# A change to a kernel

A Trainium2 kernel in raw Bass. Each change is traced through the code before it is run; then its result is given, and at the end why.

## The inputs

From the reference program:

~~~python
D_MODEL = 1024
BATCH = 1
SEQ = 256
DEPTH = 1
HEAD_DIM = 64
N_Q_HEADS = 8
N_KV_HEADS = 2
Q_GROUP = N_Q_HEADS // N_KV_HEADS
Q_WIDTH = N_Q_HEADS * HEAD_DIM
KV_WIDTH = N_KV_HEADS * HEAD_DIM
AXIS_DIM = HEAD_DIM // 2
ROPE_THETA = 10000.0
Q_BLOCK = 128
GRID_W = 64
LRU_WIDTH = D_MODEL
LRU_BLOCKS = 16
LRU_BLOCK_W = LRU_WIDTH // LRU_BLOCKS
CONV_WIDTH = 4
CONV_PAD = (1, 2)
RG_C = 8.0
N_BRANCHES = 2
IN_WIDTH = Q_WIDTH + 2 * KV_WIDTH + 2 * LRU_WIDTH + N_BRANCHES * D_MODEL
SPLITS = (Q_WIDTH, Q_WIDTH + KV_WIDTH, Q_WIDTH + 2 * KV_WIDTH,
          Q_WIDTH + 2 * KV_WIDTH + LRU_WIDTH, Q_WIDTH + 2 * KV_WIDTH + 2 * LRU_WIDTH)
N_EXPERTS = 32
TOP_K = 4
D_FF = D_MODEL
SWIGLU_LIMIT = 7.0
SWIGLU_ALPHA = 1.702
DISPATCH_BLOCK = 256
NORM_EPS = 1e-6
kernel_name = 'hybrid_gqa_rglru_moe_encoder'
_drawn_inputs = setup_inputs
def setup_inputs(seed: int = 0) -> dict:
    key = jax.random.key(seed)
    ks = jax.random.split(key, 24)
    f32 = jnp.float32
    nrm = lambda k, shape, fan_in: jax.random.normal(k, shape, f32) * (fan_in ** -0.5)
    small = lambda k, shape: 0.01 * jax.random.normal(k, shape, f32)
    gain = lambda k, shape: 1.0 + 0.05 * jax.random.normal(k, shape, f32)
    u = jax.random.uniform(ks[13], (DEPTH, 2, LRU_WIDTH), f32, 0.9, 0.999)
    s = u ** (1.0 / RG_C)
    lru_lambda = jnp.log(s) - jnp.log1p(-s)
    return {
        'x': jax.random.normal(ks[0], (BATCH, SEQ, D_MODEL), f32),
        'norm1_g': gain(ks[1], (DEPTH, D_MODEL)),
        'w_in': nrm(ks[2], (DEPTH, D_MODEL, IN_WIDTH), D_MODEL),
        'b_in': small(ks[3], (DEPTH, IN_WIDTH)),
        'q_norm_g': gain(ks[4], (DEPTH, HEAD_DIM)),
        'k_norm_g': gain(ks[5], (DEPTH, HEAD_DIM)),
        'conv_w': nrm(ks[6], (DEPTH, CONV_WIDTH, LRU_WIDTH), CONV_WIDTH),
        'conv_b': small(ks[7], (DEPTH, LRU_WIDTH)),
        'lru_wa': nrm(ks[8], (DEPTH, 2, LRU_BLOCKS, LRU_BLOCK_W, LRU_BLOCK_W), LRU_BLOCK_W),
        'lru_ba': small(ks[9], (DEPTH, 2, LRU_BLOCKS, LRU_BLOCK_W)),
        'lru_wi': nrm(ks[10], (DEPTH, 2, LRU_BLOCKS, LRU_BLOCK_W, LRU_BLOCK_W), LRU_BLOCK_W),
        'lru_bi': small(ks[11], (DEPTH, 2, LRU_BLOCKS, LRU_BLOCK_W)),
        'lru_lambda': lru_lambda,
        'w_attn_o': nrm(ks[14], (DEPTH, Q_WIDTH, D_MODEL), Q_WIDTH),
        'w_lru_o': nrm(ks[15], (DEPTH, LRU_WIDTH, D_MODEL), LRU_WIDTH),
        'w_out': nrm(ks[16], (DEPTH, D_MODEL, D_MODEL), D_MODEL),
        'norm2_g': gain(ks[17], (DEPTH, D_MODEL)),
        'w_router': nrm(ks[18], (DEPTH, D_MODEL, N_EXPERTS), D_MODEL),
        'b_router': small(ks[19], (DEPTH, N_EXPERTS)),
        'w_gu': nrm(ks[20], (DEPTH, N_EXPERTS, D_MODEL, 2 * D_FF), D_MODEL),
        'b_gu': small(ks[21], (DEPTH, N_EXPERTS, 2 * D_FF)),
        'w_down': nrm(ks[22], (DEPTH, N_EXPERTS, D_FF, D_MODEL), D_FF),
        'b_down': small(ks[23], (DEPTH, N_EXPERTS, D_MODEL)),
        'final_g': gain(ks[12], (D_MODEL,)),
    }
def setup_inputs(seed=0):
    import zlib
    import numpy as np
    out = dict(_drawn_inputs(seed))
    spreads = {}
    factors = {'q_norm_g': 3.595,
     'k_norm_g': 3.316,
     'lru_ba': 22.193,
     'lru_bi': 13.862,
     'b_gu': 8.0,
     'b_down': 8.0}
    for name, (base, spread) in spreads.items():
        noise = np.random.default_rng([zlib.crc32(name.encode()), seed]).standard_normal(out[name].shape)
        drawn = base * np.exp(spread * noise) if base else spread * noise
        out[name] = __import__('jax').numpy.asarray(drawn.astype(out[name].dtype))
    for name, factor in factors.items():
        out[name] = (out[name] * factor).astype(out[name].dtype)
    return out
~~~

## The kernel

This version passes the check below. Parts that the changes do not touch are left out, as marked.

~~~python
import numpy as np
import concourse.bass as bass
from concourse import mybir
from contextlib import ExitStack
P = 128
D = 1024
TOK = 256
T = TOK // P
KD = D // P
HD = 64
NQ, NKV = 8, 2
NH = NQ + NKV
QW, KVW = NQ * HD, NKV * HD
QKV = QW + 2 * KVW
GRID_W = 64
THETA = 10000.0
EPS = 1e-6
RG_C = 8.0
TAPS, PAD_L, PAD_R = 4, 1, 2
NE, TOPK = 32, 4
# ... lines 21 to 23 left out
CH = 4096
# ... lines 25 to 33 left out
C_G1, C_G2, C_BIN, C_CW, C_CB, C_LB, C_LAM, C_COS, C_SIN, C_BGU, C_WR = (
    0, 8, 16, 48, 80, 88, 120, 136, 264, 392, 904)
C_ALL = C_WR + KD * NE
def encoder_layer(nc, x, consts, squares, rows, pre, w_lru, w_gu, w_down, b_down, out):
    f32, f32r, bf16, i32, u32 = (mybir.dt.float32, mybir.dt.float32r, mybir.dt.bfloat16, mybir.dt.int32,
                                 mybir.dt.uint32)
    ALU, ACT, AX = mybir.AluOpType, mybir.ActivationFunctionType, mybir.AxisListType
    ctx = ExitStack()
    with ctx:
        def sb(name, shape, dt=f32):
            return ctx.enter_context(nc.sbuf_tensor(name, shape, dt))
        def sem(name):
            return ctx.enter_context(nc.semaphore(name))
# ... lines 47 to 64 left out
        qkv = late[:, KD * TOK:KD * TOK + T * QKV].rearrange("p (t w) -> p t w", t=T)
        attnT = qT
        kT = late[:, KD * TOK + T * QKV:].rearrange("p (a n) -> p a n", a=NKV)
        wrg = sb("wrg", [P, KD, NE])[:, :, :]
        tri = sb("tri", [P, 2, P], bf16)
# ... lines 70 to 76 stand in the diff
        brt = sb("brt", [P, NE])
        small = sb("small", [P, 256])
        ident, upper, ones, slotno = (sq[:, i, :] for i in range(4))
        hb = cst[:, C_BIN + 16:C_BIN + 32]
        gA = hn[:, :, :].rearrange("p t d -> p (t d)").rearrange("p (k n) -> p k n", k=KD)
        col = [0]
        def scratch(n):
            col[0] += n
# ... lines 85 to 91 stand in the diff
        lruR, lruI, lruA, lruE = (lru[:, 2048 * i:2048 * (i + 1)] for i in range(4))
        x2T = lruI.rearrange("p (t k n) -> p t k n", t=T, k=KD)
        rec_hi, rec_lo = kn(lru_r[:, 2048:4096]), kn(wide_r[:, KD * TOK:])
# ... lines 95 to 134 left out
        ps = ctx.enter_context(nc.psum_tensor("ps", [P, 8, BANK], f32))
        def half(bank, h):
            return ps[:, bank, h * TOK:(h + 1) * TOK]
        x_in, cst_in, tables_in, sq_in, bias_in, late_in, out_done_dma = (
            sem(n) for n in ("x_in", "cst_in", "tables_in", "sq_in", "bias_in", "late_in", "out_stored"))
        slot_full = [sem(f"slot_full{i}") for i in range(SLOTS)]
        extra_full = [sem(f"extra_full{i}") for i in range(2)]
        half_full = sem("half_full")
        router_in = sem("router_weights_in")
        lruw_in = sem("lru_weights_in")
        split_hi, split_lo = sem("chunk_high"), sem("chunk_low")
        h_hi, h_lo, rec_split, attn_split = (sem(n) for n in ("h_high", "h_low", "rec_split", "attn_split"))
        chunk_used = [sem(f"chunk_used{j}") for j in range(PER)]
        gu_done, dn_done = chunk_used[3], chunk_used[5]
        v_step, a_step = sem("v_step"), sem("a_step")
        sq_sum, var_inv, rstd_ok, normed = sem("sq_sum"), sem("var_inv"), sem("rstd_ok"), sem("normed")
        tposed, hT_v = sem("tposed"), sem("hT_v")
        group_done, group_read = sem("group_done"), sem("group_read")
        qkv_done, qkv_ok = sem("qkv_done"), sem("qkv_ok")
        conv_ok, conv_half = sem("conv_ok"), sem("conv_half")
        margins = sem("margins")
        gate_ps, gate_read, lru_x, lru_t, lru_w, lru_s, lru_unit = (
# ... lines 157 to 162 stand in the diff
            sem(n) for n in ("score_ps", "max_ok", "exp_ok", "prob_ok", "probT_ps", "probT_ok", "pv_ps", "attn_ok"))
        branch_ps, merged_ok, mixed_ps, x2_ok = sem("branch_ps"), sem("merged_ok"), sem("mixed"), sem("x2_ok")
        logit_ps, top_ok, ex_ok, mask_ok, rank_ps, gateT_ps, cols_ok, passes_ok, tri_ok = (
            sem(n) for n in ("logit_ps", "top_ok", "top_exp_ok", "mask_ok", "rank_ps", "gateT_ps",
                             "cols_ok", "passes_ok", "tri_ok"))
        sel_ok, xg_ps, xg_cp, xT_ps, xg_ok, gu_v, gu_a, tp_ps, tp_read, sgate_ok, sg_ps, sg_ok = (
            sem(n) for n in ("sel_ok", "xg_ps", "xg_copied", "xgT_ps", "xg_ok", "gu_copied_v", "gu_copied_a", "tp_ps",
                             "tp_read", "sel_gate_ok", "sgT_ps", "sgT_ok"))
        g_ok, sig_ok, u_ok, a1_ok, act_ok, out_ok, y_ok = (
            sem(n) for n in ("g_clamped", "sigmoid_ok", "u_clamped", "gated_ok", "act_ok", "out_ok", "y_ok"))
        fin_ok, zeros = sem("fin_ok"), sem("zeros_ok")
        mix_part = sem("mix_part")
        last_in = [sem(f"last_quarter_in{r}") for r in range(8)]
        last_out = sem("last_out_v")
        block = ctx.enter_context(nc.Block())
# ... lines 178 to 190 left out
        def extra_rows(x, r):
            return late[:, r * 2048:(r + 1) * 2048] if x == 0 else (pbuf, xr_flat)[r][:, 0:2048]
        def slot(s):
            return ring[s][:, :] if s < SLOTS - 1 else wide[:, :]
        CONSUMED = ([(group_done, 4), (group_done, 8), (qkv_done, T), (qkv_done, 2 * T)]
# ... lines 196 to 201 stand in the diff
        PLACE = [2 * (c % PAIRS) for c in range(PRE - 2)] + [LOWS, 2]
        def low(c):
            return ring_r[PLACE[c]][:, 0:WIDTH[c]]
# ... lines 205 to 218 left out
        def _(sp):
            for t in range(T):
                sp.dma_start(x_sb[:, t, :], x[t * P:(t + 1) * P, :]).then_inc(x_in, 16)
            def expert_load(k):
# ... lines 223 to 225 left out
                if i >= SLOTS:
                    n0, j0 = step_of(RING_CHUNKS[i - SLOTS])
                    sp.wait_ge(chunk_used[j0], n0 + 1 if j0 < 4 else n0 + AHEAD)
                else:
                    for freed in FREED.get(s, ()):
                        sp.wait_ge(*freed)
                if k == HALF:
                    half_load(slot(s)[:, 0:2048], k, 0, slot_full[s])
                else:
                    sp.dma_start(slot(s), expert_src(n if j < 4 else n - 1, j)).then_inc(slot_full[s], 16)
            def half_load(dst, k, r, full):
                n, j = step_of(k)
                sp.dma_start(dst, expert_src(n, j)[:, r * 2048:(r + 1) * 2048]).then_inc(full, 16)
            for c in range(PRE):
                if c == 13:
# ... lines 241 to 247 stand in the diff
                elif c >= PAIRS:
# ... lines 249 to 256 stand in the diff
                    sp.dma_start(cst[:, C_COS:C_WR], consts[:, C_COS:C_WR]).then_inc(tables_in, 16)
                    for h in range(2):
                        for b in range(2):
                            of, to = slice(64 * h, 64 * h + 64), slice(b, P, 2)
                            sp.dma_start(g2[to, 4 * h:4 * h + 4],
# ... lines 262 to 265 left out
                    sp.dma_start(ring[LOWS][:, KD * TOK:], w_lru[0]).then_inc(lruw_in, 16)
                if c == 6:
                    sp.wait_ge(gate_ps, 16)
                    sp.dma_start(ring[LOWS][:, KD * TOK:], w_lru[1]).then_inc(lruw_in, 16)
# ... lines 270 to 273 left out
            sp.dma_start(late[:, :], expert_src(n, j)).then_inc(extra_full[0], 16)
            for k in (4, 5):
                expert_load(k)
            sp.wait_ge(merged_ok, KD)
# ... lines 278 to 280 left out
            sp.wait_ge(x2_ok, 2 * T)
# ... lines 282 to 298 left out
            for j, (after, used) in enumerate(LAST_AFTER):
                sp.wait_ge(chunk_used[used], sp.snap(n_pass + after))
# ... lines 301 to 303 left out
            for n in range(2 * T):
                t, cols = n // 2, slice((n % 2) * BANK, (n % 2 + 1) * BANK)
                sp.wait_ge(fin_ok, n + 1)
                sp.dma_start(out[t * P:(t + 1) * P, cols], x_sb[:, t, cols]).then_inc(out_done_dma, 16)
            sp.wait_ge(out_done_dma, 16 * 2 * T)
        @block.scalar
        def _(act):
            act.dma_start(sq[:, :, :], squares).then_inc(sq_in, 16)
            act.dma_start(cst[:, 0:C_COS], consts[:, 0:C_COS]).then_inc(cst_in, 16)
            def sum_squares(junk, src, t):
                nc.scalar.activation(junk[:, t, :], src[:, t, :], ACT.Square,
                                     accum_out=ssum[:, t:t + 1]).then_inc(sq_sum, 1)
# ... lines 316 to 319 left out
                act.wait_ge(warm_ok, times)
                nc.scalar.activation(warm, warm, ACT.Sqrt).then_inc(warm_ok, 1)
            def split_high(c, parts=range(2)):
# ... lines 323 to 329 stand in the diff
                                         ACT.Copy).then_inc(split_hi, 1)
            def group(i):
                act.wait_ge(group_done, i + 1 if i < 4 else i // 2 * 2 + 2)
                src = half(4 + i, 0) if i < 4 else half(4 + (i // 2) % 2, i % 2)
                if i < 8:
# ... lines 335 to 337 left out
                    nc.scalar.activation(xr[:, i, PAD_L:PAD_L + TOK], src, ACT.Identity,
                                         bias=cst[:, C_BIN + i:C_BIN + i + 1]).then_inc(group_read, 1)
                elif i < 16:
                    nc.scalar.activation(gelu[:, i - 8, :], src, ACT.Identity,
                                         bias=cst[:, C_BIN + i:C_BIN + i + 1]).then_inc(group_read, 1)
                else:
# ... lines 344 to 346 left out
                    nc.scalar.activation(dst, src, ACT.Tanh, scale=0.5,
                                         bias=hb[:, i - 16:i - 15]).then_inc(group_read, 1)
            def lru_gates(u, blocks):
                if u == 1 and blocks[0] == 0:
                    act.wait_ge(lru_unit, 1)
                for c in blocks:
                    for m in range(4):
# ... lines 354 to 357 left out
                        nc.scalar.activation(dst, half(6 + (n % 4) // 2, n % 2), ACT.Tanh, scale=0.5,
                                             bias=cst[:, b:b + 1]).then_inc(gate_read, 1)
            def lru_decay(u, part):
                blocks = [((4 * d + c) * TOK, 8 * d + 4 * u + c) for d in range(2) for c in range(4)]
                if part == 0:
                    act.wait_ge(gate_read, 16 * (u + 1))
                    act.wait_ge(lam_ok, 1)
                if part == 0:
                    for o, k in blocks:
                        nc.scalar.activation(lruA[:, o:o + TOK], lruR[:, o:o + TOK], ACT.Exp, scale=lam_h[:, k:k + 1],
                                             bias=lam_h[:, k:k + 1]).then_inc(lru_x, 1)
                elif part == 1:
                    act.wait_ge(lru_x, 9 * u + 8)
                    nc.scalar.activation(lruE, lruA, ACT.Square).then_inc(lru_x, 1)
                else:
                    act.wait_ge(lru_x, 9 * (u + 1))
                    for o, k in blocks:
                        nc.scalar.activation(lruR[:, o:o + TOK], lruR[:, o:o + TOK], ACT.Tanh, scale=lam_h[:, k:k + 1],
                                             bias=lam_h[:, k:k + 1]).then_inc(lru_t, 1)
            def lru_root(u):
                act.wait_ge(lru_w, u + 1)
                nc.scalar.activation(lruE, lruE, ACT.Sqrt, scale=-0.25).then_inc(lru_s, 1)
            def copy_qk():
# ... lines 381 to 385 left out
                nc.scalar.activation(kT[:, :, :].rearrange("p a n -> p (a n)"), ps[:, 2, :], ACT.Copy).then_inc(qk_cp, 1)
# ... lines 387 to 394 left out
            nc.scalar.activation(lam_t[1], lam_t[0], ACT.Exp, scale=-1.0).then_inc(lam_e, 1)
# ... lines 396 to 398 left out
            for i in range(4, 8):
                group(i)
                if i == 5:
                    split_high(Q_CHUNK + 1)
            split_high(4)
            lru_gates(0, range(4))
            act.wait_ge(qk_inv, 1)
            nc.scalar.activation(qk_rstd, qk_rstd, ACT.Sqrt).then_inc(qk_rs, 1)
# ... lines 407 to 418 stand in the diff
            split_high(7)
# ... lines 420 to 447 stand in the diff
                    split_high(11)
            load_sqrt_table(2)
            for c in range(12, PRE):
                split_high(c)
            act.wait_ge(out_ok, 1 + AHEAD)
            act.dma_start(bdn, b_down).then_inc(late_in, 16)
            for t in range(T):
                act.wait_ge(x2_ok, 2 * t + 2)
                nc.scalar.activation(qT_flat, x2[:, t, :], ACT.Square, accum_out=ssum[:, t:t + 1]).then_inc(sq_sum, 1)
# ... lines 457 to 460 left out
            for t in range(T):
                act.wait_ge(top_ok, t + 1)
                nc.scalar.activation(ex4[:, t, :], top8[:, t, 0:TOPK], ACT.Exp, bias=nmax[:, t:t + 1],
                                     accum_out=esum[:, t:t + 1]).then_inc(ex_ok, 1)
            act.wait_ge(logit_ps, T)
            o = QKV + NH * HD
            act.dma_start(fin_g, rows[0:1, o + NE:o + NE + D].to_broadcast([P, D])).then_inc(late_in, 16)
# ... lines 468 to 472 left out
            def down_copy(n, i, bank=6, sides=range(2)):
                at_least(dn_done, n + 1 + AHEAD)
                rs = slice(64 * (i % 2), 64 * (i % 2) + 64)
# ... lines 476 to 500 left out
            for t in range(T):
                act.wait_ge(y_ok, 2 * t + 2)
                nc.scalar.activation(lruA[:, t * D:(t + 1) * D].rearrange("p (b n) -> p b n", b=2),
                                     ps[:, 2 * t:2 * t + 2, :], ACT.Square,
                                     accum_out=ssum[:, t:t + 1]).then_inc(sq_sum, 1)
                root(4 + t, slice(t, t + 1))
        @block.vector
        def _(dve):
            steps = [0]
            def link(ins):
                steps[0] += 1
                ins.then_inc(v_step, 1)
                dve.wait_ge(v_step, steps[0])
# ... lines 514 to 544 left out
            def split_high(c):
                dve.wait_ge(*landed(c))
                link(high_part(high(c), whole(c)))
            def split_low(c):
                if c not in CAST_V:
                    dve.wait_ge(split_hi, casts_before(c) + 2)
                low_part(low(c), whole(c), high(c)).then_inc(split_lo, 1)
            lam = cst[:, C_LAM:C_LAM + 16]
            link(nc.vector.tensor_scalar(lam_t[0], lam, -1.0, None, ALU.mult))
            nc.vector.tensor_tensor(lam_t[0], lam_t[0], lam, ALU.max).then_inc(lam_e, 1)
# ... lines 555 to 560 left out
            split_low(0)
            split_low(1)
            dve.wait_ge(lam_e, 2)
            link(nc.vector.tensor_scalar(lam_t[2], lam_t[1], 2.0, None, ALU.add))
# ... lines 565 to 579 stand in the diff
                    split_low(Q_CHUNK + 1)
                dve.wait_ge(group_read, c + 1)
                w = [cst[:, C_CW + 8 * j + c:C_CW + 8 * j + c + 1] for j in range(TAPS)]
                b = cst[:, C_CB + c:C_CB + c + 1]
                link(nc.vector.tensor_scalar(xc[:, c, :], xr[:, c, 0:TOK], w[0], b, ALU.mult, ALU.add))
                for j in range(1, TAPS):
                    ins = nc.vector.scalar_tensor_tensor(out=xc[:, c, :], in0=xr[:, c, j:j + TOK], scalar=w[j],
                                                         in1=xc[:, c, :], op0=ALU.mult, op1=ALU.add)
                    if j < TAPS - 1:
# ... lines 589 to 595 stand in the diff
                if n == T:
                    split_low(4)
                dve.wait_ge(qkv_done, n + 1)
                w = QW if part == 0 else 2 * KVW
                o = 0 if part == 0 else QW
                nc.vector.tensor_tensor(qkv[:, t, o:o + w], ps[:, 2 * t + part, 0:w], bqkv[:, o:o + w],
                                        ALU.add).then_inc(qkv_ok, 1)
            dve.wait_ge(qkv_ok, 2 * T)
            E2 = T * NH * HD
# ... lines 605 to 635 stand in the diff
                link(nc.vector.tensor_tensor(qk4[:, t], v2, v3, ALU.add))
            kd = k_twice.rearrange("p (t g r d) -> p t g r d", t=T, g=NKV, r=2)
            for t in range(T):
                ins = nc.vector.tensor_copy(
                    kd[:, t], qkv[:, t, QW:QW + KVW].rearrange("p (g d) -> p g d", g=NKV).unsqueeze(2)
                    .to_broadcast([P, NKV, 2, HD]))
                ins.then_inc(rot_ok, 1)
            rows = lambda b: b.rearrange("p (d c n) -> p d c n", d=2, c=4)
            def lru_input(u):
                dve.wait_ge(gate_read, 16 * (u + 1))
                for d in range(2):
                    link(nc.vector.scalar_tensor_tensor(out=rows(lruI)[:, d], in0=rows(lruI)[:, d], scalar=1.0,
                                                        in1=xc[:, 4 * u:4 * u + 4, :], op0=ALU.add, op1=ALU.mult))
            def lru_square(u):
                dve.wait_ge(lru_t, 8 * (u + 1))
                nc.vector.scalar_tensor_tensor(out=lruE, in0=lruE, scalar=1.0, in1=lruR, op0=ALU.add,
                                               op1=ALU.mult).then_inc(lru_w, 1)
            def lru_scaled(u):
                dve.wait_ge(lru_s, u + 1)
                link(nc.vector.tensor_tensor(lruI, lruI, lruE, ALU.mult))
            def lru_scan(u):
                for c in range(4):
                    for d in range(2):
                        a, b, h = rows(lruA)[:, d, c, :], rows(lruI)[:, d, c, :], rows(lruR)[:, d, c, :]
                        if d == 1:
                            a, b, h = a[:, ::-1], b[:, ::-1], h[:, ::-1]
                        nc.vector.tensor_tensor_scan(h, a, b, 0.0, ALU.mult, ALU.add).then_inc(v_step, 1)
                        steps[0] += 1
                dve.wait_ge(v_step, steps[0])
            def lru_sum(u):
                nc.vector.tensor_tensor(xc[:, 4 * u:4 * u + 4, :], rows(lruR)[:, 0], rows(lruR)[:, 1],
                                        ALU.add).then_inc(lru_unit, 1)
            def recurrent_branch():
                dve.wait_ge(lru_unit, 2)
                dve.wait_ge(gelu_ok, 1)
                nc.vector.tensor_tensor(xc, xc, gelu[:, :, :], ALU.mult).then_inc(lru_unit, 1)
            def recurrent_split():
                dve.wait_ge(lru_unit, 3)
                link(high_part(rec_hi, xc))
                low_part(rec_lo, xc, rec_hi).then_inc(rec_split, 1)
            lru_input(0)
            split_low(6)
            lru_square(0)
            lru_scaled(0)
            lru_scan(0)
            lru_sum(0)
            dve.wait_ge(qk_tp, 3)
            dve.wait_ge(router_in, 8 * 16)
# ... lines 684 to 734 stand in the diff
            split_low(11)
            for g in range(KD):
                o = (g % 2) * TOK
                dve.wait_ge(branch_ps, g + 1)
                nc.vector.scalar_tensor_tensor(out=m_a[:, o:o + TOK], in0=gA[:, g, :], scalar=1.0,
                                               in1=half(4 + g % 2, 0), op0=ALU.add, op1=ALU.mult)
# ... lines 741 to 757 left out
            def second_residual(n):
# ... lines 759 to 763 left out
                nc.vector.scalar_tensor_tensor(out=x2_cols(t, h), in0=as_cols(ps[:, n, :]), scalar=0.5,
                                               in1=as_cols(x_sb[:, t, h * BANK:(h + 1) * BANK]), op0=ALU.mult,
                                               op1=ALU.add).then_inc(x2_ok, 1)
# ... lines 767 to 784 left out
            def first_ranks(t):
# ... lines 786 to 788 left out
                link(nc.vector.tensor_scalar(rank_col[:, t, 0:NE], ranked[:, t, :], -FAR, None, ALU.add))
                nc.vector.tensor_scalar(sel_next[:, t, :], slotno[:, 0:CAP], rank_col[:, t, 0:1], rstd[:, t:t + 1],
                                        ALU.is_equal, ALU.mult).then_inc(sel_ok, 1)
            for n in range(3):
                second_residual(n)
# ... lines 794 to 800 stand in the diff
            top_experts(0)
            first_ranks(0)
            top_values(1)
# ... lines 804 to 810 left out
            nc.vector.tensor_reduce(gate, hotg.rearrange("p t k e -> p t e k"), AX.X, ALU.add).then_inc(mask_ok, 1)
# ... lines 812 to 826 left out
            nc.vector.tensor_scalar(passes[:, 1:2], rnd, float(NE), -float(UNROLL), ALU.mult, ALU.add).then_inc(passes_ok, 1)
# ... lines 828 to 842 left out
            def step(n, i, last=False):
# ... lines 844 to 860 left out
                if isinstance(n, int):
                    bias = cst[:, C_BGU + 16 * n:C_BGU + 16 * (n + 1)]
                else:
                    bias = cst[:, bass.ds(dve.snap((n & (NE - 1)) * 16) + C_BGU, 16)]
                nc.vector.tensor_tensor(gub.rearrange("p (j n) -> p j n", j=16),
                                        ps[:, 4:6, :].rearrange("p b (j n) -> p (b j) n", n=CAP),
                                        bias.unsqueeze(2).to_broadcast([P, 16, CAP]), ALU.add).then_inc(tp_read, 1)
# ... lines 868 to 872 left out
                nc.vector.scalar_tensor_tensor(out=gv[:, :, 1, :], in0=gv[:, :, 1, :], scalar=1.0, in1=gv[:, :, 0, :],
                                               op0=ALU.add, op1=ALU.mult).then_inc(a1_ok, 1)
# ... lines 875 to 890 left out
            for t in range(T):
                inverse_variance(ssum[:, t:t + 1], 2 * T + t + 1)
                dve.wait_ge(rstd_ok, 4 + t)
                for h in range(2):
# ... lines 895 to 900 stand in the diff
                pe.wait_ge(split_lo, c + 1)
            def product(dst, sides, start=True, stop=True):
                for q, (a, b) in enumerate(((0, 0), (1, 0), (0, 1))):
                    for k, (st, mv) in enumerate(sides):
# ... lines 905 to 973 left out
            for j in range(2):
                for jj in range(2):
                    for t in range(T):
                        a = 2 * j + jj
                        ins = nc.tensor.transpose(ps[:, j, jj * TOK + t * P:jj * TOK + (t + 1) * P],
                                                  qkv[:, t, a * P:(a + 1) * P], ident)
                ins.then_inc(qk_tp, 1)
            for g in range(NKV):
                for t in range(T):
                    ins = nc.tensor.transpose(ps[:, 2, g * TOK + t * P:g * TOK + (t + 1) * P], kd[:, t, g, :], ident)
# ... lines 984 to 1030 stand in the diff
                first = 12 * g
                if g == 0:
                    pe.wait_ge(rec_split, 1)
# ... lines 1034 to 1149 left out
            def gate_up(n, i, j):
                c = chunk_no(n, j) if isinstance(n, int) else j - 2
                if isinstance(n, int) and c in EXTRA:
                    x = EXTRA.index(c)
                    pe.wait_ge(extra_full[x], 16 * (x + 1))
                    rows = [extra_rows(x, r) for r in range(2)]
                else:
                    s = ring_ready(c, n, i)
                    rows = [slot(s)[:, r * 2048:(r + 1) * 2048] for r in range(2)]
# ... lines 1159 to 1257 left out
def _layouts(a):
# ... lines 1259 to 1262 left out
    for m, w in enumerate((a["lru_wa"][0, 0], a["lru_wi"][0, 0], a["lru_wa"][0, 1], a["lru_wi"][0, 1])):
        for r in range(2):
            rs = slice(64 * r, 64 * r + 64)
            gates[:, rs, m, :, rs] = w[r::2].reshape(2, 4, 64, 64).transpose(0, 2, 1, 3)
    kv = w_in[:, :, QW:QKV].reshape(P, -1)
    kv = np.concatenate([kv, np.zeros((P, CH - kv.shape[1]), np.float32)], axis=1)
    rest = [w_in[:, :, o + 1024 + 512 * i:o + 1536 + 512 * i] for i in range(6)]
    mix = [w.transpose(1, 0, 2) for w in a["w_out"][0].reshape(2, 4, P, D)]
    both = np.concatenate([a["w_lru_o"][0], a["w_attn_o"][0]]).reshape(12, P, KD, P).transpose(1, 2, 0, 3)
    both = both.reshape(P, 3, CH).transpose(1, 0, 2)
# ... lines 1273 to 1275 left out
    rows = TOK // GRID_W
# ... lines 1277 to 1281 left out
    cos = np.concatenate([np.cos(ang_r)] * 2 + [np.cos(ang_c)] * 2, axis=1).astype(f32)
    sin = np.concatenate([-np.sin(ang_r), np.sin(ang_r), -np.sin(ang_c), np.sin(ang_c)], axis=1).astype(f32)
# ... lines 1284 to 1312 left out
~~~

## The check

Each version is built for the chip and then run in the instruction-level simulator with its race detector on. The run must end, and the outputs must be finite and agree with the reference within bounds. A version can fail by a data race, a semaphore race, a deadlock, NaN or inf, wrong values, a read of memory that it has not written, or a refusal by the build. The simulator fills memory that was never written with NaN and refuses most reads of bytes that still belong to an earlier tile.

## Change 1, to the kernel above

~~~diff
--- before.py
+++ after.py
@@ -70,7 +70,10 @@
         pbuf = sb("pbuf", [P, 4 * T * TOK])
         prob = pbuf[:, 0:2 * T * TOK].rearrange("p (a t n) -> p a t n", a=2, t=T)
         probT = pbuf[:, 2 * T * TOK:].rearrange("p (a t n) -> p a t n", a=2, t=T)
-        bqkv, gains = pbuf[:, 0:QKV], pbuf[:, QKV:QKV + NH * HD]
+        bqkv, gain_q, gain_k = pbuf[:, 0:QKV], pbuf[:, QKV:QKV + HD], pbuf[:, QKV + HD:QKV + 2 * HD]
+        rope_tab = pbuf[:, QKV + 2 * HD:QKV + 2 * HD + 4 * T * HD]
+        cos_q, sin_q, cos_k, sin_k = (rope_tab[:, T * HD * i:T * HD * (i + 1)].rearrange("p (t d) -> p t d", t=T)
+                                      for i in range(4))
         k_twice = pbuf[:, QKV + NH * HD:QKV + NH * HD + T * NKV * P]
         cst = sb("cst", [P, C_ALL])
         sq = sb("sq", [P, 4, P])
@@ -85,7 +88,7 @@
             return small[:, col[0] - n:col[0]]
         ssum, rstd = scratch(2), scratch(2)
         qk_rstd = scratch(T * NH)
-        lam_h, lam_f = scratch(16), scratch(16)
+        lam_h, q_scale = scratch(16), scratch(T * NH)
         warm = scratch(1)
         lam_t = [scratch(16) for _ in range(4)]
         neg_max, exp_sum = scratch(4), scratch(4)
@@ -157,6 +160,7 @@
             sem(n) for n in ("lru_gate_ps", "lru_gate_read", "lru_exp", "lru_t", "lru_w", "lru_s", "lru_unit"))
         gelu_ok, xT_v, xT_a, wrg_ok, warm_ok = (
             sem(n) for n in ("gelu_ok", "x2T_v", "x2T_a", "router_weights_ok", "warm_ok"))
+        tables_ok, scale_ok = sem("rope_tables_ok"), sem("q_scale_ok")
         lam_e, lam_ok, hb_ok = sem("lam_exp"), sem("lam_ok"), sem("half_bias_ok")
         qk_inv, qk_rs, rot_ok, qk_tp, qk_cp = sem("qk_inv"), sem("qk_rs"), sem("rot_ok"), sem("qk_tposed"), sem("qk_copied")
         score_ps, max_ok, exp_ok, prob_ok, pT_ps, pT_ok, pv_ps, attn_ok = (
@@ -196,6 +200,7 @@
                     + [(group_done, 12 + 4 * i) for i in range(6)])
         IN_CHUNK, Q_CHUNK, BR_CHUNK, MIX_CHUNK = [0, 1, 4, 5, 6, 7, 8, 9], 2, [10, 11, 13], [12, 14]
         CAST_V = (5, 9)
+        SCORES_AT, VALUES_FROM, VALUES_AT = (16, 19, 22, 25), (19, 22, 25, 28), (21, 23, 26, 29)
         def casts_before(c):
             return 2 * sum(b not in CAST_V for b in range(c))
         WIDTH = [KD * 2 * KVW if c == Q_CHUNK + 1 else CH for c in range(PRE)]
@@ -241,7 +246,7 @@
                     sp.wait_ge(group_done, 32)
                     sp.wait_ge(gate_ps, 32)
                 elif c == 14:
-                    sp.wait_ge(pv_ps, NQ)
+                    sp.wait_ge(pv_ps, NQ // 2)
                     half_load(extra_rows(1, 0), EXTRA[1], 0, extra_full[1])
                     half_load(wide[:, 0:2048], 3, 0, slot_full[SLOTS - 1])
                     sp.wait_ge(branch_ps, 3)
@@ -249,8 +254,9 @@
                     sp.wait_ge(*CONSUMED[c - PAIRS])
                 sp.dma_start(whole(c), pre[c, :, 0:WIDTH[c]]).then_inc(slot_full[PLACE[c]], 16)
                 if c == 1:
-                    sp.dma_start(pbuf[:, 0:QKV + NH * HD], rows[0:1, 0:QKV + NH * HD].to_broadcast([P, QKV + NH * HD])
+                    sp.dma_start(pbuf[:, 0:QKV + HD], rows[0:1, 0:QKV + HD].to_broadcast([P, QKV + HD])
                                  ).then_inc(bias_in, 16)
+                    sp.dma_start(gain_k, rows[0:1, QKV + QW:QKV + QW + HD].to_broadcast([P, HD])).then_inc(bias_in, 16)
                     o = QKV + NH * HD
                     sp.dma_start(brt[:, :], rows[0:1, o:o + NE].to_broadcast([P, NE])).then_inc(bias_in, 16)
                 if c == 2:
@@ -323,7 +329,7 @@
                 act.wait_ge(*landed(c))
                 if c == 13:
                     act.wait_ge(lru_unit, 3)
-                    act.wait_ge(pv_ps, NQ)
+                    act.wait_ge(pv_ps, NQ // 2)
                 w = WIDTH[c] // 2
                 for i in parts:
                     nc.scalar.activation(high(c)[:, i * w:(i + 1) * w], whole(c)[:, i * w:(i + 1) * w],
@@ -407,12 +413,15 @@
             split_high(6)
             for i in range(8, 14):
                 group(i)
-                if i % 2 == 1:
-                    lru_decay(0, i // 2 - 4)
+                if i == 9:
+                    lru_decay(0, 0)
+                if i == 11:
+                    lru_decay(0, 1)
+                    lru_decay(0, 2)
             copy_qk()
+            lru_root(0)
             for i in range(14, 16):
                 group(i)
-            lru_root(0)
             act.wait_ge(group_read, 16)
             gelu_all = gelu[:, :, :].rearrange("p k n -> p (k n)")
             nc.scalar.activation(gelu_all, gelu_all, ACT.Gelu_apprx_tanh).then_inc(gelu_ok, 1)
@@ -420,28 +429,36 @@
             for i in range(16, 32):
                 if 17 <= i < 21:
                     lru_gates(1, [i - 17])
-                s = i - 18
-                if 0 <= s - 2 < NQ:
-                    h = s - 2
-                    act.wait_ge(pT_ps, h + 1)
-                    nc.scalar.activation(probT[:, h % 2, :, :].rearrange("p a n -> p (a n)"), ps[:, 2, :],
+                if i in VALUES_FROM:
+                    j = VALUES_FROM.index(i)
+                    act.wait_ge(pT_ps, j + 1)
+                    if j >= 1:
+                        act.wait_ge(pv_ps, j)
+                    nc.scalar.activation(pbuf[:, 2 * T * TOK:], ps[:, 2:4, :].rearrange("p b n -> p (b n)"),
                                          ACT.Copy).then_inc(pT_ok, 1)
-                if 0 <= s < NQ:
-                    act.wait_ge(max_ok, s + 1)
-                    for t in range(T):
-                        b = (s % 2) * T + t
-                        nc.scalar.activation(prob[:, s % 2, t, :], ps[:, s % 2, t * TOK:(t + 1) * TOK], ACT.Exp,
-                                             bias=neg_max[:, b:b + 1], scale=HD ** -0.5,
-                                             accum_out=exp_sum[:, b:b + 1]).then_inc(exp_ok, 1)
+                if i in SCORES_AT:
+                    j = SCORES_AT.index(i)
+                    act.wait_ge(max_ok, j + 1)
+                    if j >= 1:
+                        act.wait_ge(pT_ps, j)
+                    for a in range(2):
+                        for t in range(T):
+                            b, h = a * T + t, t * NH + 2 * j + a
+                            nc.scalar.activation(prob[:, a, t, :], ps[:, a, t * TOK:(t + 1) * TOK], ACT.Exp,
+                                                 bias=neg_max[:, b:b + 1], scale=q_scale[:, h:h + 1],
+                                                 accum_out=exp_sum[:, b:b + 1]).then_inc(exp_ok, 1)
                 if i % 2 == 1:
                     group(i - 1)
                     group(i)
-                if 20 <= i < 23:
-                    lru_decay(1, i - 20)
-                if i == 24:
+                if i == 20:
+                    lru_decay(1, 0)
+                if i == 21:
+                    lru_decay(1, 1)
+                    lru_decay(1, 2)
+                if i == 23:
                     lru_root(1)
-                if i in (18, 19):
-                    split_high(8, [i - 18])
+                if i in (17, 18):
+                    split_high(8, [i - 17])
                 if i in (26, 27):
                     split_high(10, [i - 26])
                 if i == 30:
@@ -565,15 +582,15 @@
             link(nc.vector.reciprocal(lam_t[2], lam_t[2]))
             link(nc.vector.tensor_tensor(lam_t[1], lam_t[1], lam_t[2], ALU.mult))
             link(nc.vector.tensor_tensor(lam_t[2], lam_t[1], lam_t[1], ALU.mult))
-            link(nc.vector.tensor_scalar(lam_t[3], lam_t[2], 1.0 / 17, 1.0 / 15, ALU.mult, ALU.add))
-            for q in (13, 11, 9, 7, 5, 3, 1):
-                link(nc.vector.tensor_tensor(lam_t[3], lam_t[3], lam_t[2], ALU.mult))
-                link(nc.vector.tensor_scalar(lam_t[3], lam_t[3], 1.0 / q, None, ALU.add))
-            link(nc.vector.tensor_tensor(lam_t[3], lam_t[3], lam_t[1], ALU.mult))
-            link(nc.vector.tensor_scalar(lam_t[0], lam, 0.0, RG_C, ALU.min, ALU.mult))
-            link(nc.vector.tensor_scalar(lam_t[3], lam_t[3], 2 * RG_C, None, ALU.mult))
-            link(nc.vector.tensor_tensor(lam_f, lam_t[0], lam_t[3], ALU.subtract))
-            nc.vector.tensor_scalar(lam_h, lam_f, 0.5, None, ALU.mult).then_inc(lam_ok, 1)
+            link(nc.vector.tensor_scalar(lam_t[3], lam_t[2], 1.0 / 17, None, ALU.mult))
+            for q in (15, 13, 11, 9, 7, 5, 3):
+                link(nc.vector.scalar_tensor_tensor(out=lam_t[3], in0=lam_t[3], scalar=1.0 / q, in1=lam_t[2],
+                                                    op0=ALU.add, op1=ALU.mult))
+            link(nc.vector.scalar_tensor_tensor(out=lam_t[3], in0=lam_t[3], scalar=1.0, in1=lam_t[1],
+                                                op0=ALU.add, op1=ALU.mult))
+            link(nc.vector.tensor_scalar(lam_t[0], lam, 0.0, 0.5 * RG_C, ALU.min, ALU.mult))
+            nc.vector.scalar_tensor_tensor(out=lam_h, in0=lam_t[3], scalar=-RG_C, in1=lam_t[0],
+                                           op0=ALU.mult, op1=ALU.add).then_inc(lam_ok, 1)
             split_low(Q_CHUNK)
             for c in range(KD):
                 if c == 4:
@@ -589,7 +606,7 @@
                         link(ins)
                     else:
                         ins.then_inc(conv_ok, 1)
-            dve.wait_ge(bias_in, 32)
+            dve.wait_ge(bias_in, 48)
             dve.wait_ge(tables_in, 16)
             for n in range(2 * T):
                 part, t = n // T, n % T
@@ -605,31 +622,32 @@
             qk4 = qkv[:, :, 0:NH * HD].rearrange("p t (h d) -> p t h d", h=NH)
             E1 = NH * HD
             w1 = xr_flat[:, 0:E2]
-            v1 = w1.rearrange("p (t h d) -> p t h d", t=T, h=NH)
             v2, v3 = (w.rearrange("p (h d) -> p h d", h=NH) for w in (xr_flat[:, E2:E2 + E1], pbuf[:, 0:E1]))
             dve.wait_ge(conv_ok, KD)
-            link(nc.vector.tensor_tensor(v1, qk4, qk4, ALU.mult))
+            link(nc.vector.tensor_tensor(w1.rearrange("p (t h d) -> p t h d", t=T, h=NH), qk4, qk4, ALU.mult))
             link(nc.vector.tensor_reduce(qk_rstd, w1.rearrange("p (g d) -> p g d", d=HD), AX.X, ALU.add))
             link(nc.vector.tensor_scalar(qk_rstd, qk_rstd, 1.0 / HD, EPS, ALU.mult, ALU.add))
             nc.vector.reciprocal(qk_rstd, qk_rstd).then_inc(qk_inv, 1)
             split_high(5)
             split_low(5)
             dve.wait_ge(qk_rs, 1)
+            dve.wait_ge(tables_ok, 6)
+            kv = qkv[:, :, QW:QW + KVW].rearrange("p t (g d) -> p t g d", g=NKV)
+            r_k = qk_rstd.rearrange("p (t h) -> p t h", t=T)[:, :, NQ:NH]
+            link(nc.vector.tensor_tensor(kv, kv, r_k.unsqueeze(3).to_broadcast([P, T, NKV, HD]), ALU.mult))
+            nc.vector.tensor_scalar(q_scale, qk_rstd, HD ** -0.5, None, ALU.mult).then_inc(scale_ok, 1)
+            sides = ((slice(0, NQ), NQ, cos_q, sin_q), (slice(NQ, NH), NKV, cos_k, sin_k))
             for t in range(T):
-                r = qk_rstd[:, t * NH:(t + 1) * NH].unsqueeze(2).to_broadcast([P, NH, HD])
-                link(nc.vector.tensor_tensor(v1[:, t], qk4[:, t], r, ALU.mult))
-                link(nc.vector.tensor_tensor(v1[:, t], v1[:, t], gains[:, :].rearrange("p (h d) -> p h d", h=NH),
-                                             ALU.mult))
-                cos = cst[:, C_COS + t * HD:C_COS + (t + 1) * HD].unsqueeze(1).to_broadcast([P, NH, HD])
-                link(nc.vector.tensor_tensor(v2, v1[:, t], cos, ALU.mult))
-                Q4 = HD // 4
-                s5 = v1[:, t].rearrange("p h (a b i) -> p h a b i", a=2, b=2)
+                s5 = qk4[:, t].rearrange("p h (a b i) -> p h a b i", a=2, b=2)
                 d5 = v3.rearrange("p h (a b i) -> p h a b i", a=2, b=2)
-                for b in range(2):
+                for hs, n, cos, sin in sides:
+                    nc.vector.tensor_tensor(v2[:, hs], qk4[:, t, hs], cos[:, t].unsqueeze(1).to_broadcast([P, n, HD]),
+                                            ALU.mult).then_inc(v_step, 1)
+                    steps[0] += 1
+                    sin4 = sin[:, t].rearrange("p (a b i) -> p a b i", a=2, b=2)
                     for a in range(2):
-                        o = C_SIN + t * HD + (2 * a + b) * Q4
-                        sin = cst[:, o:o + Q4].unsqueeze(1).to_broadcast([P, NH, Q4])
-                        nc.vector.tensor_tensor(d5[:, :, a, b, :], s5[:, :, a, 1 - b, :], sin,
+                        nc.vector.tensor_tensor(d5[:, hs, a], s5[:, hs, a, ::-1, :],
+                                                sin4[:, a].unsqueeze(1).to_broadcast([P, n, 2, HD // 4]),
                                                 ALU.mult).then_inc(v_step, 1)
                         steps[0] += 1
                 dve.wait_ge(v_step, steps[0])
@@ -684,51 +702,49 @@
             nc.vector.tensor_tensor(wrg, cst[:, C_WR:C_WR + KD * NE].rearrange("p (k e) -> p k e", k=KD),
                                     g2.unsqueeze(2).to_broadcast([P, KD, NE]),
                                     ALU.mult).then_inc(wrg_ok, 1)
-            def head_max(h):
-                b = (h % 2) * T
-                dve.wait_ge(score_ps, h + 1)
-                link(nc.vector.tensor_reduce(neg_max[:, b:b + T], ps[:, h % 2, :].rearrange("p (t n) -> p t n", t=T),
-                                             AX.X, ALU.max))
-                nc.vector.tensor_scalar(neg_max[:, b:b + T], neg_max[:, b:b + T], -(HD ** -0.5), None,
-                                        ALU.mult).then_inc(max_ok, 1)
-            def head_norm(h):
-                b = (h % 2) * T
-                dve.wait_ge(exp_ok, T * (h + 1))
-                link(nc.vector.reciprocal(exp_sum[:, b:b + T], exp_sum[:, b:b + T]))
-                for t in range(T):
-                    nc.vector.tensor_scalar(prob[:, h % 2, t, :], prob[:, h % 2, t, :], exp_sum[:, b + t:b + t + 1],
-                                            None, ALU.mult).then_inc(prob_ok, 1)
+            dve.wait_ge(scale_ok, 1)
+            def pair_max(j):
+                dve.wait_ge(score_ps, j + 1)
+                link(nc.vector.tensor_reduce(neg_max, ps[:, 0:2, :].rearrange("p a (t n) -> p (a t) n", t=T), AX.X, ALU.max))
+                by_head = lambda b: b.rearrange("p (a t) -> p a t", a=2)
+                nc.vector.scalar_tensor_tensor(out=by_head(neg_max), in0=by_head(neg_max), scalar=-1.0,
+                                               in1=q_scale.rearrange("p (t h) -> p h t", t=T)[:, 2 * j:2 * j + 2, :],
+                                               op0=ALU.mult, op1=ALU.mult).then_inc(max_ok, 1)
+            def pair_norm(j):
+                dve.wait_ge(exp_ok, 2 * T * (j + 1))
+                link(nc.vector.reciprocal(exp_sum, exp_sum))
+                for a in range(2):
+                    for t in range(T):
+                        b = a * T + t
+                        nc.vector.tensor_scalar(prob[:, a, t, :], prob[:, a, t, :], exp_sum[:, b:b + 1],
+                                                None, ALU.mult).then_inc(prob_ok, 1)
             def pair_attn(j):
-                dve.wait_ge(pv_ps, 2 * j + 2)
-                nc.vector.tensor_copy(attnT[:, j, :], half(3, 0)).then_inc(attn_ok, 1)
-            for s in range(NQ + 3):
-                if 1 <= s <= NQ:
-                    head_norm(s - 1)
-                if s < NQ:
-                    head_max(s)
-                if s >= 4 and s % 2 == 0:
-                    pair_attn((s - 4) // 2)
-                if s == 0:
-                    split_low(7)
-                if s == 2:
-                    split_low(8)
-                if s == 3:
-                    lru_input(1)
-                if s == 5:
-                    lru_square(1)
-                if s == 6:
-                    split_high(9)
-                    split_low(9)
-                if s == 7:
-                    lru_scaled(1)
-                if s == 8:
-                    lru_scan(1)
-                    split_low(10)
-                if s == 9:
-                    lru_sum(1)
-                    recurrent_branch()
-                if s == 10:
-                    recurrent_split()
+                dve.wait_ge(pv_ps, j + 1)
+                nc.vector.tensor_copy(attnT[:, j, :], half(6 + j % 2, 0)).then_inc(attn_ok, 1)
+            pair_max(0)
+            pair_norm(0)
+            split_low(7)
+            pair_max(1)
+            pair_norm(1)
+            lru_input(1)
+            split_low(8)
+            pair_attn(0)
+            pair_max(2)
+            pair_norm(2)
+            lru_square(1)
+            split_high(9)
+            split_low(9)
+            pair_attn(1)
+            pair_max(3)
+            lru_scaled(1)
+            pair_norm(3)
+            lru_scan(1)
+            pair_attn(2)
+            lru_sum(1)
+            recurrent_branch()
+            split_low(10)
+            recurrent_split()
+            pair_attn(3)
             dve.wait_ge(attn_ok, NQ // 2)
             link(high_part(attn_hi, attnT[:, :, :]))
             low_part(attn_lo, attnT[:, :, :], attn_hi).then_inc(attn_split, 1)
@@ -794,7 +810,7 @@
             transposed_copy(0)
             inverse_variance(ssum[:, 0:1], T + 1)
             second_residual(3)
-            dve.wait_ge(bias_in, 32)
+            dve.wait_ge(bias_in, 48)
             top_values(0)
             transposed_copy(1)
             inverse_variance(ssum[:, 1:2], T + 2)
@@ -895,6 +911,20 @@
                     cols = slice(h * BANK, (h + 1) * BANK)
                     nc.vector.scalar_tensor_tensor(out=x_sb[:, t, cols], in0=ps[:, 2 * t + h, :], scalar=rstd[:, t:t + 1],
                                                    in1=fin_g[:, cols], op0=ALU.mult, op1=ALU.mult).then_inc(fin_ok, 1)
+        @block.gpsimd
+        def _(pool):
+            pool.wait_ge(bias_in, 48)
+            pool.wait_ge(tables_in, 16)
+            halves = lambda b: b.rearrange("p t (a b i) -> p t a b i", a=2, b=2)
+            cos_in, sin_in = (cst[:, o:o + T * HD].rearrange("p (t d) -> p t d", t=T) for o in (C_COS, C_SIN))
+            for gain, cos, sin in ((gain_q, cos_q, sin_q), (gain_k, cos_k, sin_k)):
+                nc.gpsimd.tensor_tensor(cos, cos_in, gain.unsqueeze(1).to_broadcast([P, T, HD]),
+                                        ALU.mult).then_inc(tables_ok, 1)
+                other = gain.rearrange("p (a b i) -> p a b i", a=2, b=2)
+                for b in range(2):
+                    nc.gpsimd.tensor_tensor(halves(sin)[:, :, :, b], halves(sin_in)[:, :, :, b],
+                                            other[:, :, 1 - b].unsqueeze(1).to_broadcast([P, T, 2, HD // 4]),
+                                            ALU.mult).then_inc(tables_ok, 1)
         @block.tensor
         def _(pe):
             def chunk_in(c):
@@ -984,47 +1014,50 @@
             ins.then_inc(qk_tp, 1)
             for i in range(14, 16):
                 group(i)
-            def scores(h):
-                rs = slice(64 * (h % 2), 64 * (h % 2) + 64)
-                if h >= 2:
-                    pe.wait_ge(exp_ok, T * (h - 1))
+            def scores(j):
+                if j >= 1:
+                    pe.wait_ge(exp_ok, 2 * T * j)
                 for t in range(T):
-                    ins = nc.tensor.matmul(ps[:, h % 2, t * TOK:(t + 1) * TOK], qT[rs, h // 2, t * P:(t + 1) * P],
-                                           kT[rs, h // (NQ // NKV), :], start=True, stop=True)
+                    for a in range(2):
+                        rs = slice(64 * a, 64 * a + 64)
+                        ins = nc.tensor.matmul(ps[:, a, t * TOK:(t + 1) * TOK], qT[rs, j, t * P:(t + 1) * P],
+                                               kT[rs, 2 * j // (NQ // NKV), :], start=True, stop=True)
                 ins.then_inc(score_ps, 1)
-            def prob_transposes(h):
-                pe.wait_ge(prob_ok, T * (h + 1))
-                if h >= 1:
-                    pe.wait_ge(pT_ok, h)
+            def prob_transposes(j):
+                pe.wait_ge(prob_ok, 2 * T * (j + 1))
+                if j >= 1:
+                    pe.wait_ge(pT_ok, j)
+                for a in range(2):
+                    for kt in range(T):
+                        for t in range(T):
+                            ins = nc.tensor.transpose(ps[:, 2 + a, kt * TOK + t * P:kt * TOK + (t + 1) * P],
+                                                      prob[:, a, t, kt * P:(kt + 1) * P], ident)
+                ins.then_inc(pT_ps, 1)
+            def values(j):
+                o = QW + KVW + 2 * j // (NQ // NKV) * HD
+                pe.wait_ge(pT_ok, j + 1)
+                if j == 0:
+                    pe.wait_ge(gate_read, 32)
+                if j >= 2:
+                    pe.wait_ge(attn_ok, j - 1)
                 for kt in range(T):
-                    for t in range(T):
-                        ins = nc.tensor.transpose(ps[:, 2, kt * TOK + t * P:kt * TOK + (t + 1) * P],
-                                                  prob[:, h % 2, t, kt * P:(kt + 1) * P], ident)
-                ins.then_inc(pT_ps, 1)
-            def values(h):
-                g = h // (NQ // NKV)
-                o = QW + KVW + g * HD
-                pe.wait_ge(pT_ok, h + 1)
-                if h >= 2:
-                    pe.wait_ge(attn_ok, h // 2)
-                for kt in range(T):
-                    ins = nc.tensor.matmul(ps[64 * (h % 2):64 * (h % 2) + 64, 3, 0:TOK],
-                                           qkv[:, kt, o:o + HD], probT[:, h % 2, kt, :],
-                                           start=(kt == 0), stop=(kt == T - 1))
+                    for a in range(2):
+                        ins = nc.tensor.matmul(ps[64 * a:64 * a + 64, 6 + j % 2, 0:TOK],
+                                               qkv[:, kt, o:o + HD], probT[:, a, kt, :],
+                                               start=(kt == 0), stop=(kt == T - 1))
                 ins.then_inc(pv_ps, 1)
             for i in range(16, 32):
                 group(i)
                 if 17 <= i < 21:
                     lru_gate_products(1, [i - 17])
-                s = i - 18
-                if s == 0:
+                if i == SCORES_AT[0]:
                     pe.wait_ge(qk_cp, 3)
-                if 0 <= s - 2 < NQ:
-                    prob_transposes(s - 2)
-                if 0 <= s < NQ:
-                    scores(s)
-                if 0 <= s - 3 < NQ:
-                    values(s - 3)
+                if i in VALUES_FROM:
+                    prob_transposes(VALUES_FROM.index(i))
+                if i in SCORES_AT:
+                    scores(SCORES_AT.index(i))
+                if i in VALUES_AT:
+                    values(VALUES_AT.index(i))
             BLOCKS = CH // P
             w_br = [chunk(c, BLOCKS) for c in BR_CHUNK]
             def branches(g):
~~~

### Trace

1. The hunks, in order.
- `pbuf`: `gains` becomes `gain_q` (columns 768:832), `gain_k` (832:896) and `rope_tab` (896:1408).
- `small`: `lam_f` (16) becomes `q_scale` (20).
- New semaphores `tables_ok`, `scale_ok`; schedule constants.
- SP and ACT: `pv_ps` waits go from 8 to 4.
- SP: three loads on `bias_in`.
- ACT: decay parts 1 and 2 together, `lru_root` earlier, attention by pairs on banks 0:2 and 2:4.
- DVE: shorter lambda series; `bias_in` 48; rope from tables; pair functions; `pair_attn` reads bank 6 or 7.
- New Pool block.
- PE: `scores`, `prob_transposes`, `values` by pair.

2. Layout. 896 + 4·2·64 = 1408 = `QKV + NH * HD`, where `k_twice` starts. `prob` is 0:1024, `probT` 1024:2048, so both overlap `rope_tab`. `gain_k` loads from `rows` at 768 + 512, the first key gain of the old ten-head row. The scratch columns used in `small` grow by 4. `bias_in` reaches 48, and all three waiters use 48. `pv_ps` ends at 4, matching both edited waits.

3. Pool. Operands are SBUF only. It waits on `bias_in` and `tables_in`, writes six disjoint pieces and reads none of them. DVE reads them after `dve.wait_ge(tables_ok, 6)`. `v3` is `pbuf[:, 0:640]`, clear of the tables. The first Exp overwrites 0:1024 after `max_ok` 1, which follows `score_ps` 1, `qk_cp` 3, the transposes and the rope.

4. Arithmetic. Rope: out[b] = x[b]·g[b]·cos + x[1-b]·g[1-b]·sin[b]; the sin table takes `other[:, :, 1 - b]`, as needed. Key rstd is applied before the rope; query rstd commutes and enters as a positive scale at index `t * NH + 2 * j + a`, and `by_head` uses the same (a, t). The series expands to 1 + z/3 + ... + z^8/17, times `lam_t[1]`; `lam_h` = 4·min(lam, 0) − 8·that, half the old `lam_f`. `kv` is written under `link`; `pair_max` reads `q_scale` after `dve.wait_ge(scale_ok, 1)`.

5. Two row tiles in `scores`. a = 0 uses rows 0:64 and bank 0, a = 1 rows 64:128 and bank 1, so different row tiles never share a bank. In `values`, a = 0 writes partitions 0:64 and a = 1 partitions 64:128 of one bank with interleaved `start=True`. The Trainium skill, PSUM — Partial Sum Buffer, states that the zero region covers only the quadrants written, so the two groups are independent.

6. Banks 0 and 1. `scores(0)` follows `qk_cp` 3. `scores(j)` waits `exp_ok` 4j, which follows `max_ok` j. The DVE read and the ACT read are separated by `max_ok`. Banks 2 and 3: transposes j wait `pT_ok` j; bank 3 last held `qkv`, read before `qkv_ok` 4. Banks 6 and 7: `values(0)` waits `gate_read` 32; `values(2)` waits `attn_ok` 1, `values(3)` `attn_ok` 2, freeing banks 6 and 7.

7. `prob`, `probT`, statistics. Exp j waits `pT_ps` j, so the transposes have read `prob`, and `pair_norm(j-1)` has read `exp_sum`. Copy j waits `pv_ps` j. `pair_max(j+1)` overwrites `neg_max` after `pair_norm(j)` waited `exp_ok` 4(j+1). `attnT[:, j]` overwrites `qT[:, j]` after `pv_ps` j+1, long after `scores(j)`.

8. Decay. With part 1 waiting `lru_x` 9u+8 and part 2 waiting 9(u+1), calling them back to back stays ordered by those waits. `lru_root(0)` waits `lru_w` 1, which DVE gives after the rope, `split_low(6)` and `lru_t` 8, all fed by ACT work before it.

9. Can the weight chunks deadlock? `IN_CHUNK` puts four groups per chunk: groups 16–19 chunk 6, 20–23 chunk 7, 24–27 chunk 8, 28–31 chunk 9; `chunk_in(c)` waits `split_lo` c+1. The body of PE `group` is left out.
- i = 16: PE group 16, scores(0). ACT Exp 0. DVE `pair_max(0)`, `pair_norm(0)`, `split_low(7)`.
- i = 17–18: ACT gates block 0, groups 16, 17 (`group_done` 18), `split_high(8)`. Chunk 8 landing depends on `PAIRS`, left out; the casts move one trip earlier, yet stand after ACT groups 16, 17.
- i = 19: PE group 19, gates, transposes(0), scores(1) (`exp_ok` 4 met). ACT copy 0, Exp 1.
- i = 20–21: PE group 20 needs `split_lo` 8, given before `pair_max(1)`. ACT gates block 3 brings `gate_read` to 32; `values(0)` at 21 passes; ACT group(20) needs `group_done` 22, issued before it. DVE `lru_input(1)`, `split_low(8)`, `pair_attn(0)`.
- i = 22–23: copy 1 needs `pT_ps` 2 and `pv_ps` 1; Exp 2 needs `max_ok` 3. ACT group 22, 23, then `lru_root(1)` waits `lru_w` 2. DVE `lru_square(1)` needs `lru_t` 16 (i = 21) and follows `pair_norm(2)`, fed by Exp 2. Met.
- i = 25–26: `pair_attn(1)` needs `values(1)` at 23; `pair_max(3)` needs scores(3) at 25; chunk 9 is split before both, and needs at most groups up to 23.
- i = 28–29: transposes(3) wait `prob_ok` 16; copy 3 waits `pv_ps` 3 (i = 26); `values(3)` waits `pT_ok` 4. `split_low(10)` follows ACT casts at 26, 27. No cycle appears.

10. Gates of unit 1 write `lruR`, `lruI` behind `lru_unit` 1; DVE gives it before `pair_max(0)`. Correction to step 9: Exp 0 at i = 16 therefore also waits for `lru_sum(0)`, whose `lru_s` 1 comes from the earlier `lru_root(0)`; still acyclic.

11. Waits removed with old code. `values` lost its tie to bank 3 and now occupies banks 6, 7. DVE's `split_lo` order stays 7, 8, 9, 10, 11. Later users of banks 2, 3, 6, 7 are left out; the branch products need `attn_split`, which follows `attn_ok` 4.

12. Same-engine neighbours on DVE. The rope's final add now overwrites `qk4[:, t]` in place, after `dve.wait_ge(v_step, steps[0])`. `pair_norm(j)` scales `prob` after `exp_ok`; `reciprocal(exp_sum)` is linked. `lru_square(1)` reads `lruR` while `lru_input(1)` touches only `lruI`, `xc`. `lru_scan(1)` overwrites `lruR` after `lru_s` 2. `recurrent_branch` waits `lru_unit` 2.

13. Is ACT's read of `q_scale` ordered? `max_ok` comes from an instruction issued after the `scale_ok` wait. Is copy 0 over `rope_tab` and `k_twice` safe? `pT_ps` 1 follows PE's own `kd` transposes, confirmed by `qk_cp` 3. Does the value operand survive? `kv` covers columns 512:640 only; values sit at 640:768.

14. Operand forms in the new code: a reversed middle dimension `s5[:, hs, a, ::-1, :]` with three free dimensions; a two-bank PSUM read on ACT and DVE. The Trainium skill, Advanced Engine Details and Errata, allows one instruction to read several banks. Pool operands carry three free dimensions after indexing `b`.

15. Weighing. No certain fault was found. The riskiest access is `values` writing banks 6 and 7 that the LRU gates used, closed by `pe.wait_ge(gate_read, 32)`; next is copy j over `probT`, closed by `act.wait_ge(pv_ps, j)`. Residual risk lies in the chunk ring and bank users that are left out. The forecast is a pass.

Verdict before the run: it passes the check (chance of passing: 66 in 100).

### Result

The version passed the check. It also gave the right result on a Trainium2 chip.

## Why change 1 passed

A near version failed with a data race:

~~~text
PsumBankConflict: PSUM bank conflict (core 0): PE WRITE(ps) and the earlier DVE READ(ps) both use PSUM bank 6, partitions 0-31, and nothing orders them: the earlier instruction is DVE instruction #132 and engine PE is only synchronized with DVE instructions through #128.
Prior Instruction I-1146 : DVE TensorCopy wait:S[pv_ps]>=1 out=[dt.float32@qT_set:[[1024, 128], [1, 256]]] in=[dt.float32@ps_set+3072:[[4096, 128], [1, 256]]]  update:S[attn_ok]++1
[cut]
~~~

From that version to this one:

~~~diff
--- before.py
+++ after.py
@@ -721,5 +721,5 @@
             def pair_attn(j):
                 dve.wait_ge(pv_ps, j + 1)
-                nc.vector.tensor_copy(attnT[:, j, :], half(6, j % 2)).then_inc(attn_ok, 1)
+                nc.vector.tensor_copy(attnT[:, j, :], half(6 + j % 2, 0)).then_inc(attn_ok, 1)
             pair_max(0)
             pair_norm(0)
@@ -1043,5 +1043,5 @@
                 for kt in range(T):
                     for a in range(2):
-                        ins = nc.tensor.matmul(ps[64 * a:64 * a + 64, 6, j % 2 * TOK:(j % 2 + 1) * TOK],
+                        ins = nc.tensor.matmul(ps[64 * a:64 * a + 64, 6 + j % 2, 0:TOK],
                                                qkv[:, kt, o:o + HD], probT[:, a, kt, :],
                                                start=(kt == 0), stop=(kt == T - 1))
~~~

The weakest place is the PSUM target of the rewritten `values(j)`, which DVE drains in `pair_attn(j)` while PE already works on the next pair. PE waits only `if j >= 2: pe.wait_ge(attn_ok, j - 1)`, so `values(1)` has no wait on the copy of pair 0. That is safe only because the target alternates banks: `ps[64 * a:64 * a + 64, 6 + j % 2, 0:TOK]`, read as `half(6 + j % 2, 0)`. Pairs 0 and 2 use bank 6, pairs 1 and 3 bank 7; `values(2)` waits `attn_ok` 1 and `values(3)` waits `attn_ok` 2.

The near version kept all pairs in bank 6, alternating column halves. The message names I-1146, the DVE copy with `pv_ps>=1`, which is `pair_attn(0)` reading offset 3072 = 6·512. The message is cut before it names the PE write. Of the PE writes, the diff moves only those of `values(1)` and `values(3)`, and `values(3)` waits `attn_ok` 2, which leaves `values(1)`, on columns 256:512 of that bank.

The rule is in the Trainium skill, PSUM — Partial Sum Buffer, and the message agrees: two engines on one bank and quadrant collide even at disjoint columns, so the guard goes by bank, not by address. The same `j >= 2` wait stands in both versions; here the separate bank protects it. The near version on a chip: not run.

The trace in hindsight. Step 6 decided it: `values(2)` and `values(3)` wait `attn_ok` 1 and 2, freeing banks 6 and 7. It never asked why `values(1)` needs no such wait, and step 15 ranked the LRU-gate reuse as riskiest instead. Steps 9 and 11 rested on left-out lines (PE `group`, `PAIRS`, later users of banks 2, 3, 6, 7). The result settles those doubts: no deadlock, no race reported, and the build accepted the reversed middle dimension and two-bank reads.

To carry over. When a PSUM output is double-buffered and the writer waits only for the reader two trips back, check that the two buffers lie in different banks; two column halves of one bank on the same partitions still collide.
